# A change to a kernel

A Trainium2 kernel in raw Bass. Each change is traced through the code before it is run; then its result is given, and at the end why.

## The inputs

From the reference program:

~~~python
D_MODEL = 1024
BATCH = 1
SEQ = 256
DEPTH = 2
DEC_BATCH = 8
DEC_SEQ = 8
PAST_LEN = 2048
PAGE_SIZE = 128
CHUNK = 128
D_A = D_MODEL // 2
CH_A = 128
G_A = D_A // CH_A
D_B = D_MODEL // 2
EXPAND_B = 128
H_B = D_B // EXPAND_B
DK_B = EXPAND_B
DV_B = D_B // H_B
HGRN_CHUNK = 64
SPLITS = [D_A, D_A, D_B, D_B, D_B, D_B, D_MODEL, D_MODEL]
IN_COLS = sum(SPLITS)
D_FF = ((8 * D_MODEL // 3 + 127) // 128) * 128
N_EXPERTS = 8
TOP_K = 2
N_DENSE = (DEPTH + 1) // 2
N_MOE = DEPTH // 2
EPS = 1e-6
kernel_name = "gmlp_hgrn2_gated_hybrid_step"
_drawn_inputs = setup_inputs
def setup_inputs(seed: int = 0) -> dict:
    key = jax.random.key(seed)
    ks = jax.random.split(key, 24)
    f32 = jnp.float32
    def nrm(k, shape, scale):
        return jax.random.normal(k, shape, f32) * scale
    def gain(k, shape):
        return 1.0 + 0.05 * jax.random.normal(k, shape, f32)
    return {
        "x_prompt": nrm(ks[0], (BATCH, SEQ, D_MODEL), 1.0),
        "x_sample": nrm(ks[1], (DEC_BATCH, DEC_SEQ, D_MODEL), 1.0),
        "state_hgrn": nrm(ks[2], (DEPTH, DEC_BATCH, H_B, DK_B, DV_B), 0.5),
        "norm_mix_g": gain(ks[3], (DEPTH, D_MODEL)),
        "w_in": nrm(ks[4], (DEPTH, D_MODEL, IN_COLS), D_MODEL ** -0.5),
        "ln_v_g": gain(ks[5], (DEPTH, D_A)),
        "ln_v_b": nrm(ks[6], (DEPTH, D_A), 0.02),
        "w_spatial": nrm(ks[7], (DEPTH, G_A, CHUNK, CHUNK), CHUNK ** -0.5),
        "b_spatial": gain(ks[8], (DEPTH, G_A, CHUNK)),
        "lower_bounds": nrm(ks[9], (DEPTH, D_B), 0.5),
        "hgrn_norm_g": gain(ks[10], (DEPTH, D_B)),
        "w_branch_a": nrm(ks[11], (DEPTH, D_A, D_MODEL), D_A ** -0.5),
        "w_branch_b": nrm(ks[12], (DEPTH, D_B, D_MODEL), D_B ** -0.5),
        "w_out": nrm(ks[13], (DEPTH, D_MODEL, D_MODEL), D_MODEL ** -0.5),
        "norm_ffn_g": gain(ks[14], (DEPTH, D_MODEL)),
        "dense_w_gate": nrm(ks[15], (N_DENSE, D_MODEL, D_FF), D_MODEL ** -0.5),
        "dense_w_up": nrm(ks[16], (N_DENSE, D_MODEL, D_FF), D_MODEL ** -0.5),
        "dense_w_down": nrm(ks[17], (N_DENSE, D_FF, D_MODEL), D_FF ** -0.5),
        "router_w": nrm(ks[18], (N_MOE, D_MODEL, N_EXPERTS), D_MODEL ** -0.5),
        "moe_w_gate": nrm(ks[19], (N_MOE, N_EXPERTS, D_MODEL, D_FF), D_MODEL ** -0.5),
        "moe_w_up": nrm(ks[20], (N_MOE, N_EXPERTS, D_MODEL, D_FF), D_MODEL ** -0.5),
        "moe_w_down": nrm(ks[21], (N_MOE, N_EXPERTS, D_FF, D_MODEL), D_FF ** -0.5),
        "final_norm_g": gain(ks[22], (D_MODEL,)),
    }
def setup_inputs(seed=0):
    import zlib
    import numpy as np
    out = dict(_drawn_inputs(seed))
    spreads = {}
    factors = {}
    for name, (base, spread) in spreads.items():
        noise = np.random.default_rng([zlib.crc32(name.encode()), seed]).standard_normal(out[name].shape)
        drawn = base * np.exp(spread * noise) if base else spread * noise
        out[name] = __import__('jax').numpy.asarray(drawn.astype(out[name].dtype))
    for name, factor in factors.items():
        out[name] = (out[name] * factor).astype(out[name].dtype)
    return out
~~~

## The kernel

This version passes the check below. Parts that the changes do not touch are left out, as marked.

~~~python
import concourse.bass as bass
from concourse import mybir
from contextlib import ExitStack
def hybrid_trunk_program(nc, A, OUT):
    F = mybir.dt.float32
    R = mybir.dt.float32r
    I32 = mybir.dt.int32
    U32 = mybir.dt.uint32
    ALU = mybir.AluOpType
    ACT = mybir.ActivationFunctionType
    D = A["x_prompt"].shape[2]
    TP = A["x_prompt"].shape[1]
    NSEQ, LS = A["x_sample"].shape[0], A["x_sample"].shape[1]
    T = TP + NSEQ * LS
    LAYERS = A["w_in"].shape[0]
    KD = D // 128
    DA = A["ln_v_g"].shape[1]
    H = DA // 128
# ... lines 19 to 24 left out
    CH = 64
    NPC = TP // CH
    PAIRS = TP // 128
    EPS = 1e-6
    LEVELS = [32, 16, 8, 4, 2, 1]
# ... lines 30 to 43 left out
    def rows(w, k0, kt, c0, cols):
        return w[k0 * 128:(k0 + kt) * 128, c0:c0 + cols].rearrange("(k p) n -> p k n", p=128)
# ... lines 46 to 70 left out
    for L in range(LAYERS):
# ... lines 72 to 98 left out
    ECH = []
    for j, (c0, cols) in enumerate(groups):
        for s in ("gate", "up"):
            kt = CHUNK // cols
            for part in range(KD // kt):
                ECH.append((s, j, part, part * kt, kt, c0, cols))
# ... lines 105 to 112 left out
    at = [-(-nc.sbuf_base // 32) * 32]
    def place(name, shape, dt=F, offset=None):
        size = 4
        for s in shape[1:]:
            size *= s
        if offset is None:
            offset = at[0]
            at[0] += -(-size // 32) * 32
        return nc.alloc_sbuf_tensor_at(name, shape, dt, offset=offset)
# ... lines 122 to 128 left out
    xh = place("moving_high", [128, KD, T], R)
    xl_at = at[0]
    xl = place("moving_low", [128, KD, T], R)
    ident = place("identity", [128, 128])
# ... lines 133 to 139 stand in the diff
    HROWS = HS * LS
    hmask = place("half_sequence_mask", [64, HS])
    hmask2 = place("half_sequence_mask_upper", [64, HS])
    iota1 = place("iota_from_one", [128, 128])
# ... lines 144 to 162 left out
    el = place("chunk_decay", [128, H, NPC + NSEQ])
# ... lines 164 to 171 left out
    full = place("more_blocks", [128, NMORE + 1], I32)
    items = place("block_items", [128, NMORE], I32)
    fullf = place("more_blocks_f", [128, 3, NMORE])
    rw = place("router", [128, KD, NE])
    region = at[0]
    def later(name, shape, dt, offset):
        return place(name, shape, dt, offset)
    W5 = 4 * H * T
    ahi = later("a_high", [128, H, T], R, region)
    alo = later("a_low", [128, H, T], R, region + W5)
    gb = later("gate_b", [128, KD, T], F, region)
    o = region + 2 * W5
    u = later("u_or_out_gate", [128, H, T], F, o); o += W5
    V = later("value", [128, NT, DA], F, o); o += 4 * NT * DA
# ... lines 186 to 193 stand in the diff
    E = later("level_decay", [128, H, T], F, o); o += W5
    Q = later("query", [128, H, T], F, o); o += W5
    k_at = o
    K = later("key", [128, H, T], F, o); o += W5
# ... lines 198 to 201 left out
    QE = later("query_decayed", [128, H, T], F, o); o += W5
    assert o <= nc.sbuf_usable_end, (o, nc.sbuf_usable_end)
    S12 = later("state_1_2", [128, 2, H, 128], F, e_at)
    S34 = later("state_3_4", [128, 2, H, 128], F, z_at)
# ... lines 206 to 211 left out
    rh = later("scaled_high", [128, KD, T], R, region)
    rl = later("scaled_low", [128, KD, T], R, region + 2 * W5)
    fh = later("hidden_high", [128, KF, T], R, region)
    fl = later("hidden_low", [128, KF, T], R, region + 4 * KF * T)
    o = region + 8 * KF * T
# ... lines 217 to 219 left out
    o = region
# ... lines 221 to 226 left out
    pick_t = later("pick_turned", [128, T], R, region + 4 * NT * D)
    yh = later("last_out_high", [128, D], R, region + 4 * NT * D + 4 * T)
    yl = later("last_out_low", [128, D], R, region + 4 * NT * D + 4 * T + 4 * D)
# ... lines 230 to 258 left out
    bank = [ctx.enter_context(nc.psum_tensor(f"bank{i}", [128, 512], F)) for i in range(8)]
# ... lines 260 to 328 left out
    score_ready = sem("score_ready")
    upd_psum = sem("state_update_psum")
    state_ready = sem("state_ready")
    o_psum = sem("out_psum")
    o_ready = sem("out_ready")
# ... lines 334 to 411 left out
    def group_tiles(j):
        c0, cols = groups[j]
        return range(c0 // 128, (c0 + cols) // 128)
# ... lines 415 to 418 left out
        more = eng.value_load(full[0:1, bass.ds(n, 1)], min_val=0, max_val=1)
# ... lines 420 to 431 left out
    def base(L):
# ... lines 433 to 435 left out
    NLEV = len(LEVELS)
# ... lines 437 to 439 left out
    GATES_AT, KEYS_AT, SUMS_AT, DECAYS_AT, DIAGONAL_AT, TURN_AT, SCORES_AT, LN_AT, MIX_AT = 2, 3, 4, 5, 6, 7, 7, 6, 10
    STATES_AT, OUT_AT, SAMPLE_AT, ONORM_AT, B_AT = 14, 15, 16, 20, 21
    def score_groups(lv):
        return 2 if lv <= LS // 2 else 1
    NSCORE = sum(score_groups(lv) for lv in [0] + LEVELS)
    def score_count(L, li):
        return NSCORE * L + sum(score_groups(lv) for lv in ([0] + LEVELS)[:li])
    def halves(X, lv, n):
        v = X[:, :, 0:n].rearrange("p h (b c) -> p h b c", c=2 * lv)
        return v[:, :, :, 0:lv], v[:, :, :, lv:2 * lv], v[:, :, :, lv - 1:lv].broadcast_to([128, H, n // (2 * lv), lv])
    def tokens_of(lv):
        return T if lv <= LS // 2 else TP
    P_MIX, P_FFN, P_LB, P_HG = 0, LAYERS * KD, 2 * LAYERS * KD, 2 * LAYERS * KD + LAYERS * H
    block = ctx.enter_context(nc.Block())
    @block.sync
    def _(sp):
        sp.dma_start(xt[:, 0:PAIRS, :], A["x_prompt"][0].rearrange("(t p) d -> p t d", p=128)).then_inc(x_in[0], 16)
        sp.dma_start(xt[0:64, PAIRS, :], A["x_sample"].rearrange("b j d -> (b j) d")).then_inc(x_in[1], 16)
# ... lines 458 to 460 left out
        for c, (src, kt, cols) in enumerate(chunks):
            for half in range(2):
                p = 2 * c + half
                ks = slice(half * (kt // 2), (half + 1) * (kt // 2))
# ... lines 465 to 468 left out
        def load_expert(item, e):
            for i, (kind, j, part, k0, kt, c0, cols) in enumerate(ECH):
                for half in range(2):
                    p = 2 * i + half
                    sp.wait_ge(low_done, 2 * NEC * item + (2 * NDENSE + p - RING + 1))
                    sp.dma_start(raw[:, p % RING, 0:kt // 2 * cols].rearrange("p (k n) -> p k n", n=cols),
                                 rows(A["moe_w_" + kind][0, e], k0 + half * (kt // 2), kt // 2, c0, cols)).then_inc(
# ... lines 476 to 479 left out
        for n, t in enumerate(ENDS):
            sp.wait_ge(fout_ready, n + 1)
            if t < PAIRS:
# ... lines 483 to 487 left out
    def _(pool):
        links = [0]
        def link(ins):
            links[0] += 1
            ins.then_inc(pool_link, 1)
            pool.wait_ge(pool_link, links[0])
# ... lines 494 to 501 left out
        nc.gpsimd.affine_select(out=ident[:], in_=ident[:], compare_op=ALU.not_equal, fill=1.0, base=0,
                                pattern=[[-1, 128]], channel_multiplier=1).then_inc(first_ready, 1)
        pool.wait_ge(first_ready, 3)
        link(nc.gpsimd.affine_select(out=upper[:], in_=ones[:], compare_op=ALU.is_ge, fill=0.0, base=0,
                                     pattern=[[1, 128]], channel_multiplier=-1))
        link(nc.gpsimd.iota(iota[:], pattern=[[1, 128]], base=0, channel_multiplier=0,
                            allow_small_or_imprecise_dtypes=True))
        link(nc.gpsimd.iota(iota1[:], pattern=[[1, 128]], base=1, channel_multiplier=0,
                            allow_small_or_imprecise_dtypes=True))
        link(nc.gpsimd.iota(own_row[:], pattern=[[0, 1]], base=T, channel_multiplier=1,
# ... lines 512 to 528 stand in the diff
        link(nc.gpsimd.memset(bmask[:], 1.0))
        link(nc.gpsimd.affine_select(out=bmask[:], in_=bmask[:], compare_op=ALU.is_ge, fill=0.0, base=0,
                                     pattern=[[-LS, NSEQ]], channel_multiplier=1))
        link(nc.gpsimd.affine_select(out=bmask[:], in_=bmask[:], compare_op=ALU.is_ge, fill=0.0, base=LS - 1,
                                     pattern=[[LS, NSEQ]], channel_multiplier=-1))
        for m, row0 in ((hmask, 0), (hmask2, HROWS)):
            link(nc.gpsimd.memset(m[:], 1.0))
            link(nc.gpsimd.affine_select(out=m[:], in_=m[:], compare_op=ALU.is_ge, fill=0.0, base=-row0,
                                         pattern=[[-LS, HS]], channel_multiplier=1))
            link(nc.gpsimd.affine_select(out=m[:], in_=m[:], compare_op=ALU.is_ge, fill=0.0, base=row0 + LS - 1,
                                         pattern=[[LS, HS]], channel_multiplier=-1))
        link(nc.gpsimd.tensor_tensor(hmask[:], hmask[:], hmask2[:], ALU.add))
        nc.gpsimd.tensor_copy(r8[:].rearrange("p (b t) -> p b t", t=LS),
                              ident[0:LS, 0:LS].unsqueeze(1).broadcast_to([LS, NSEQ, LS])).then_inc(consts_ready, 1)
        def load_s0(L, hd):
            pool.dma_start(s0[hd][:], A["state_hgrn"][L, :, hd].rearrange("b p v -> p b v")).then_inc(s0_in[hd], 16)
        def spread_values(L, hd):
            values = V[0:64, PAIRS, 128 * hd:128 * hd + 128]
            nc.gpsimd.tensor_tensor(vex[:], values.unsqueeze(1).broadcast_to([64, HS, 128]),
                                    hmask[:].unsqueeze(2).broadcast_to([64, HS, 128]), ALU.mult).then_inc(vex_ready, 1)
# ... lines 549 to 551 left out
        for L in range(LAYERS):
            pool.wait_ge(layer_in, 64 * (L + 1))
            pool.wait_ge(vn_ready, NT * (L + 1))
            pool.dma_start(OUT["v_rows"][L].rearrange("b j c -> (b j) c"), vn[0:64, PAIRS, :]).then_inc(vrow_out, 16)
# ... lines 556 to 559 left out
            pool.wait_ge(act_emptied, tile[(L, "value", NT - 1)][3])
            spread_values(L, 0)
            pool.wait_ge(mix_psum, H * (L + 1))
            pool.wait_ge(vrow_out, 16 * (L + 1))
            load_s0(L, 1)
            pool.wait_ge(state_ready, NPC * (L + 1))
            pool.dma_start(OUT["prompt_state"][L, 0].rearrange("h p v -> p h v"), S34[:, 1]).then_inc(pstate_out, 16)
            pool.wait_ge(o_psum, H * (L + 1))
            load_s0(L, 2)
            load_s0(L, 3)
            for hd in range(H):
                if hd + 1 < H:
                    pool.wait_ge(su_psum, H * L + hd + 1)
                    spread_values(L, hd + 1)
                pool.wait_ge(s0_ready, H * L + hd + 1)
# ... lines 575 to 586 left out
        pool.dma_start(HN[0:TP, 0:HALF].rearrange("(t p) d -> p t d", p=128), hn[:, 0:PAIRS, 0:HALF]).then_inc(hn_first, 16)
        pool.dma_start(HN[TP:T, 0:HALF], hn[0:64, PAIRS, 0:HALF]).then_inc(hn_first, 16)
# ... lines 589 to 596 left out
        pool.dma_start(SUM[0:TP].rearrange("(t p) d -> p t d", p=128), acc[:, 0:PAIRS, :]).then_inc(y_added, 16)
        pool.dma_start(SUM[TP:T], acc[0:64, PAIRS, :]).then_inc(y_added, 16)
# ... lines 599 to 621 left out
    def _(act):
        links = [0]
        fn = nc.scalar.activation
        def link(ins):
            links[0] += 1
            ins.then_inc(act_link, 1)
            act.wait_ge(act_link, links[0])
        def split_high(c, half):
# ... lines 630 to 634 left out
            fn(whi[:, p % RING, 0:n], raw[:, p % RING, 0:n], ACT.Copy).then_inc(high_done, 1)
# ... lines 636 to 647 left out
        def scaled_high_part(n, j):
            act.wait_ge(scaled_ready, KD * (n - 1) + j + 1)
            fn(scaled_operands(n)[0][:, j, :], xn[:, j, :], ACT.Copy).then_inc(scaled_high, 1)
        def norm(n, parts=True, after_root=None, midway=None):
# ... lines 652 to 657 left out
            if parts:
                for j in range(KD):
                    if midway and j == KD // 2:
                        midway()
                    if n == 2:
                        act.wait_ge(pe_mark, mark_after[2 * base(n // 2) + j // (KD // 2)])
                    act.wait_ge(xn_ready, KD * n + j + 1)
                    fn(xh[:, j, :], xn[:, j, :], ACT.Copy).then_inc(xh_ready, 1)
        def empties(L, sec, j, out, f, psz=128, cols=T, scale=1.0):
# ... lines 667 to 669 left out
        def normed_rows(hf_):
            for t, (_, sz) in enumerate(TOK):
                act.wait_ge(hn_psum, NT * hf_ + t + 1)
                fn(hn[0:sz, t, 512 * hf_:512 * hf_ + 512], bank[4 + t][0:sz, :], ACT.Copy).then_inc(y_ready, 1)
        nc.scalar.preload_act_table(ACT.Sqrt)
        act.wait_ge(first_ready, 3)
        for j in range(KD):
            square(0, j)
            if j % 2:
                fn(h[:, j, :], bank[j % 4][:, 0:T], ACT.Copy).then_inc(h_odd, 1)
# ... lines 680 to 688 left out
        for L in range(LAYERS):
            if L:
                norm(2 * L)
            for i, (sec, part) in enumerate(MIX):
                c = base(L) + i
                split_high(c + AHEAD, 0)
                if SAMPLE_AT < i <= SAMPLE_AT + H:
# ... lines 696 to 699 left out
                    fn(sq[:, hd % 2, :], Q[:, hd], ACT.Square).then_inc(osq_ready, 1)
                if i == B_AT:
                    for hd in range(H):
                        act.wait_ge(b_ready, H * L + hd + 1)
                        fn(bhi[:, hd], Q[:, hd], ACT.Copy).then_inc(b_high, 1)
                if sec == "forget":
                    for j in (2 * part, 2 * part + 1):
                        empties(L, sec, j, G[:, j, :], ACT.Copy)
                elif sec == "q":
                    for j in (2 * part, 2 * part + 1):
                        empties(L, sec, j, Q[:, j, :], ACT.Silu)
                elif sec == "value" and part == 1:
                    for j, (_, sz) in enumerate(TOK):
                        empties(L, sec, j, V[0:sz, j, :], ACT.Copy, sz, DA)
# ... lines 714 to 771 left out
                if i == KEYS_AT:
# ... lines 773 to 775 left out
                    else:
# ... lines 777 to 781 left out
                        link(fn(QE[:], Z[:], ACT.Abs))
                        link(fn(QE[:], QE[:], ACT.Exp, scale=-1.0))
                        fn(QE[:], QE[:], ACT.Ln, bias=1.0).then_inc(softplus_b, 1)
                if i == TURN_AT:
                    for j, (_, sz) in enumerate(TOK):
                        act.wait_ge(kdt_psum, NT * L + j + 1)
                        fn(kdt[0:sz, j, :], bank[4 + j][0:sz, :], ACT.Copy).then_inc(kdt_ready, 1)
                if SCORES_AT <= i + 1 < SCORES_AT + NLEV:
                    li = i + 1 - SCORES_AT
                    n = tokens_of(LEVELS[li])
                    act.wait_ge(lev_diff, NLEV * L + li + 1)
                    fn(E[:, :, 0:n], E[:, :, 0:n], ACT.Exp).then_inc(lev_exp, 1)
                if MIX_AT <= i < MIX_AT + H:
                    g = i - MIX_AT
                    act.wait_ge(a_ready, H * L + g + 1)
                    fn(ahi[:, g], u[:, g], ACT.Copy).then_inc(a_high, 1)
                if i == OUT_AT:
                    for hd in range(H):
                        act.wait_ge(o_psum, H * L + hd + 1)
                        fn(Q[:, hd, :], bank[4 + hd][:, 0:T], ACT.Copy).then_inc(o_ready, 1)
                if i == ONORM_AT:
                    act.wait_ge(ostat_psum, H * (L + 1))
                    sums = bank[7][:, 0:H * NT].rearrange("p (h t) -> p h t", t=NT)
                    fn(orc[:], sums, ACT.Sqrt, bias=eps_t[:], scale=1.0 / 128).then_inc(oroot_ready, 1)
                if sec == "branch_b":
                    for j in range(4 * part, 4 * part + 4):
                        act.wait_ge(merged_ready, KD * L + j + 1)
                        fn(xh[:, j, :], xn[:, j, :], ACT.Copy, scale=0.5).then_inc(merged_high, 1)
            if L % 2 == 0:
# ... lines 811 to 815 left out
                for i, (sec, part) in enumerate(FFN):
                    c = first_chunk[(L, "gate")] + i
                    split_high(c + AHEAD, 0)
                    if sec == "gate":
                        if part:
                            act.wait_ge(dve_emptied, tile[(L, "up", 2 * part - 1)][3])
                        for j in (0, 1):
                            empties(L, sec, 2 * part + j, sg[:, j, :], ACT.Silu if part else ACT.Copy)
# ... lines 824 to 835 left out
                    if sec == "up":
                        for j in (0, 1):
                            act.wait_ge(dve_emptied, tile[(L, "up", 2 * part + j)][3])
                            fn(fh[:, 2 * part + j, :], hf[:, j, :], ACT.Copy).then_inc(hid_high, 1)
        normed_rows(1)
        act.wait_ge(y_ready, NO)
        act.dma_start(HN[0:TP, 512:D].rearrange("(t p) d -> p t d", p=128), hn[:, 0:PAIRS, 512:D]).then_inc(hn_out, 16)
        act.dma_start(HN[TP:T, 512:D], hn[0:64, PAIRS, 512:D]).then_inc(hn_out, 16)
# ... lines 844 to 847 left out
        for n, (t, hf_) in enumerate(OUTS):
            act.wait_ge(sum_psum, n + 1)
            fn(acc[0:TOK[t][1], t, 512 * hf_:512 * hf_ + 512], bank[ROW_BANK[n % 3]][0:TOK[t][1], :], ACT.Copy).then_inc(
# ... lines 851 to 854 left out
        def expert_in_high(item):
            for hh in range(2):
                act.wait_ge(xg_psum, 2 * item + hh + 1)
                fn(xeh[:, 4 * hh:4 * hh + 4, :], bank[hh][:], ACT.Copy).then_inc(xg_high, 1)
        def hidden_high(item, j):
            ts = group_tiles(j)
            act.wait_ge(het_psum, NG * item + j + 1)
            fn(heh[:, ts[0]:ts[-1] + 1, :], bank[4 + j % 2][:, 0:128 * len(ts)], ACT.Copy).then_inc(heh_ready, 1)
        def high_of(item, i, half):
# ... lines 864 to 867 left out
            fn(whi[:, p % RING, 0:n], raw[:, p % RING, 0:n], ACT.Copy).then_inc(high_done, 1)
        def chunk(item, i, last, ahead):
# ... lines 870 to 890 left out
            if kind == "down" and j == PICK_AT and not ahead:
# ... lines 892 to 895 left out
                fn(pick_t[:], bank[0][:, 0:T], ACT.Copy).then_inc(pickt_ready, 1)
            if i == NEC - 1 and not ahead:
                act.wait_ge(kept, item + 1)
                for hh in range(2):
# ... lines 900 to 903 left out
                    fn(yh[:, 512 * hh:512 * hh + 512], bank[DOWN_BANK + hh][:], ACT.Copy, scale=gate_s[:, 0:1]).then_inc(
                        y_ready, 1)
            if i == NEC - 1 and ahead:
                act.wait_ge(pe_mark, 2 * NEC * item + (MB + 2 * NEC))
                act.wait_ge(kept, item + 1)
                for hh in range(2):
                    fn(Y[:, 512 * hh:512 * hh + 512], bank[DOWN_BANK + hh][:], ACT.Copy, scale=gate_s[:, 0:1]).then_inc(
# ... lines 911 to 934 left out
    def _(dve):
        links = [0]
        v = nc.vector
        def link(ins):
            links[0] += 1
            ins.then_inc(dve_link, 1)
            dve.wait_ge(dve_link, links[0])
# ... lines 942 to 1011 left out
        link(v.scalar_tensor_tensor(out=lbt[:, 1], in0=lbt[:, 0], scalar=0.0, in1=lbt[:, 4], op0=ALU.min,
                                    op1=ALU.subtract))
        v.tensor_tensor(lbt[:, 2], lbt[:, 1], lbt[:, 0], ALU.subtract).then_inc(lb_ready, 1)
        for L in range(LAYERS):
            if L:
                norm(2 * L)
            def b_low_part(hd, L=L):
                dve.wait_ge(b_high, H * L + hd + 1)
                v.tensor_tensor(blo[:, hd], Q[:, hd], bhi[:, hd].bitcast(F), ALU.subtract).then_inc(b_low, 1)
# ... lines 1021 to 1024 left out
            for i, (sec, part) in enumerate(MIX):
# ... lines 1026 to 1068 left out
                if i == SUMS_AT:
                    dve.wait_ge(logsig_ready, L + 1)
                    if L:
                        dve.wait_ge(softplus_b, L)
                        dve.wait_ge(bound_arg, L)
                        link(v.scalar_tensor_tensor(out=Z[:], in0=Z[:], scalar=0.0, in1=QE[:], op0=ALU.max, op1=ALU.add))
# ... lines 1075 to 1078 left out
                if i == DECAYS_AT:
                    dve.wait_ge(cum_ready, H * (L + 1))
                    link(v.tensor_tensor(Z[:, :, 0:TP].rearrange("p h (c t) -> p h c t", t=CH),
                                         G[:, :, CH - 1:TP:CH].unsqueeze(3).broadcast_to([128, H, NPC, CH]),
                                         G[:, :, 0:TP].rearrange("p h (c t) -> p h c t", t=CH), ALU.subtract))
                    v.tensor_tensor(Z[:, :, TP:T].rearrange("p h (c t) -> p h c t", t=LS),
                                    G[:, :, TP + LS - 1:T:LS].unsqueeze(3).broadcast_to([128, H, NSEQ, LS]),
                                    G[:, :, TP:T].rearrange("p h (c t) -> p h c t", t=LS),
                                    ALU.subtract).then_inc(gap_ready, 1)
                    dve.wait_ge(expg_ready, L + 1)
                    link(v.tensor_copy(el[:, :, 0:NPC], E[:, :, CH - 1:TP:CH]))
                    link(v.tensor_copy(el[:, :, NPC:], E[:, :, TP + LS - 1:T:LS]))
                    dve.wait_ge(act_emptied, tile[(L, "q", H - 1)][3])
                    v.tensor_tensor(QE[:], Q[:], E[:], ALU.mult).then_inc(qdec_ready, 1)
# ... lines 1093 to 1097 left out
                    link(v.memset(sc[:], 0.0))
                    link(v.memset(scs[:], 0.0))
                if i == B_AT:
                    dve.wait_ge(s0_out[0], 16 * (L + 1))
                    for hd in range(H):
                        dve.wait_ge(ospread_psum, H * L + hd + 1)
                        link(v.tensor_tensor(Q[:, hd], Q[:, hd], bank[4 + hd][:, 0:T], ALU.mult))
                        dve.wait_ge(act_emptied, tile[(L, "out_gate", hd)][3])
                        v.scalar_tensor_tensor(out=Q[:, hd], in0=Q[:, hd],
# ... lines 1107 to 1116 left out
                if i == 0:
                    dve.wait_ge(wst_psum, L + 1)
                    dve.wait_ge(consts_ready, 1)
                    v.tensor_tensor(wst[:], bank[7][:].rearrange("p (g t) -> p g t", g=H),
                                    upper[:].unsqueeze(1).broadcast_to([128, H, 128]), ALU.mult).then_inc(wst_ready, 1)
                if i == 2:
                    dve.wait_ge(wsd_psum, L + 1)
                    for g in range(H):
                        ins = v.tensor_tensor(wsd[:, g].rearrange("p (b t) -> p b t", t=LS),
                                              bank[7][0:64, 64 * g:64 * g + 64].rearrange("p (b t) -> p b t", t=LS),
                                              bmask[:].unsqueeze(2).broadcast_to([64, NSEQ, LS]), ALU.mult)
                        ins.then_inc(wsd_ready, 1)
                if SCORES_AT <= i < SCORES_AT + NLEV:
                    li = i - SCORES_AT
                    n = tokens_of(LEVELS[li])
                    ea, eb, _ = halves(E, LEVELS[li], n)
                    za, zb, _ = halves(Z, LEVELS[li], n)
                    ka, _, _ = halves(K, LEVELS[li], n)
                    _, qb, _ = halves(Q, LEVELS[li], n)
                    dve.wait_ge(lev_exp, NLEV * L + li + 1)
                    if li == 0:
                        dve.wait_ge(kdt_psum, NT * (L + 1))
                    else:
                        dve.wait_ge(score_psum, score_count(L, li + 1))
                    v.tensor_tensor(za, ka, ea, ALU.mult)
                    v.tensor_tensor(zb, qb, eb, ALU.mult).then_inc(lev_prod, 1)
                if SCORES_AT <= i + 1 < SCORES_AT + NLEV:
                    li = i + 1 - SCORES_AT
                    n = tokens_of(LEVELS[li])
                    ga, gb2, ref = halves(G, LEVELS[li], n)
                    ea, eb, _ = halves(E, LEVELS[li], n)
                    if li == 0:
                        dve.wait_ge(qdec_ready, L + 1)
                    else:
                        dve.wait_ge(lev_prod, NLEV * L + li)
                    v.tensor_tensor(ea, ref, ga, ALU.subtract)
                    v.tensor_tensor(eb, gb2, ref, ALU.subtract).then_inc(lev_diff, 1)
                if i == DIAGONAL_AT or SCORES_AT < i <= SCORES_AT + NLEV:
                    li = max(0, i - SCORES_AT)
                    k = score_count(L, li)
                    lv = ([0] + LEVELS)[li]
# ... lines 1158 to 1169 stand in the diff
                                          bank[6][0:64, 0:64 * H].rearrange("p (h t) -> p h t", h=H)).then_inc(
                                              score_ready, 1)
                if i == LN_AT:
                    for j, (_, sz) in enumerate(TOK):
# ... lines 1174 to 1186 left out
                if MIX_AT <= i < MIX_AT + H:
# ... lines 1188 to 1192 left out
                    link(v.tensor_tensor(t1[:, 0:TP].rearrange("p (c t) -> p c t", t=128),
                                         b[:, 0:TP].rearrange("p (c t) -> p c t", t=128),
                                         bsp[:, g].unsqueeze(1).broadcast_to([128, PAIRS, 128]), ALU.add))
                    link(v.tensor_tensor(t1[:, TP:T].rearrange("p (c t) -> p c t", t=LS),
                                         b[:, TP:T].rearrange("p (c t) -> p c t", t=LS),
                                         bsp[:, g, 0:LS].unsqueeze(1).broadcast_to([128, NSEQ, LS]), ALU.add))
# ... lines 1199 to 1201 left out
                if i == STATES_AT:
                    for n in range(NPC):
                        dve.wait_ge(upd_psum, NPC * L + n + 1)
                        dst = (S12 if n < 2 else S34)[:, n % 2]
# ... lines 1206 to 1208 left out
                        dve.wait_ge(state_ready, NPC * L + n)
                        src = (S12 if n - 1 < 2 else S34)[:, (n - 1) % 2]
                        for hd in range(H):
                            ins = v.scalar_tensor_tensor(out=dst[:, hd], in0=src[:, hd], scalar=el[:, hd, n:n + 1],
                                                         in1=bank[4 + n][:, 128 * hd:128 * hd + 128],
                                                         op0=ALU.mult, op1=ALU.add)
                        ins.then_inc(state_ready, 1)
                if SAMPLE_AT <= i < SAMPLE_AT + H:
                    hd = i - SAMPLE_AT
                    dve.wait_ge(so_psum, H * L + hd + 1)
                    dve.wait_ge(o_ready, H * L + hd + 1)
                    link(v.tensor_tensor(Q[:, hd, TP:T], Q[:, hd, TP:T], bank[6][:, 0:64], ALU.add))
                    dve.wait_ge(su_psum, H * L + hd + 1)
                    st = s0[hd]
                    for b in range(NSEQ):
                        ins = v.scalar_tensor_tensor(out=st[:, b], in0=st[:, b], scalar=el[:, hd, NPC + b:NPC + b + 1],
                                                     in1=bank[4 + b // 4][:, 128 * (b % 4):128 * (b % 4) + 128],
                                                     op0=ALU.mult, op1=ALU.add)
# ... lines 1227 to 1271 left out
        row = iota[:, 0:NE].unsqueeze(1).broadcast_to([128, NT, NE])
        link(v.tensor_tensor(m1[:], row, topf[:, :, 0:1].broadcast_to([128, NT, NE]), ALU.is_equal))
        link(v.tensor_tensor(m2[:], row, topf[:, :, 1:2].broadcast_to([128, NT, NE]), ALU.is_equal))
# ... lines 1275 to 1281 left out
        def gates():
# ... lines 1283 to 1287 left out
            v.tensor_copy(pair[:, :, 2:3], rcol[:].unsqueeze(2))
# ... lines 1289 to 1294 left out
            link(v.tensor_tensor(m1[:], m1[:], g1[:, 2].unsqueeze(2).broadcast_to([128, NT, NE]), ALU.mult))
            link(v.tensor_tensor(m2[:], m2[:], g1[:, 3].unsqueeze(2).broadcast_to([128, NT, NE]), ALU.mult))
# ... lines 1297 to 1302 left out
        def choose(item, e, shifts=1):
# ... lines 1304 to 1307 left out
            v.tensor_tensor(pair[:, :, 0:1], tok_back[:].unsqueeze(2), slot[:, :, bass.ds(e, 1)], ALU.subtract)
            v.tensor_tensor(pick[:], iota1[:].unsqueeze(1).broadcast_to([128, NT, CAP]),
                            slot[:, :, bass.ds(e, 1)].broadcast_to([128, NT, CAP]), ALU.is_equal).then_inc(pick_ready, 1)
# ... lines 1311 to 1358 left out
        def chunk(item, i, last, ahead, e=None):
            if i + AHEAD < last:
                low_of(item, i + AHEAD, 0)
            kind, j, c0, cols = ECH[i][0], ECH[i][1], ECH[i][5], ECH[i][6]
# ... lines 1363 to 1440 left out
    def _(pe):
        mm = nc.tensor.matmul
# ... lines 1443 to 1447 left out
        def products(L, sec, c, tiles, first, last, mh, ml, k0=0, ready=None, between=None):
# ... lines 1449 to 1566 left out
        def router_products(ks):
            pe.wait_ge(router_in, 16)
            for k in ks:
                pe.wait_ge(xn_ready, KD * (2 * LAYERS - 1) + k + 1)
                for t, (t0, sz) in enumerate(TOK):
                    ins = mm(bank[7][0:sz, NE * t:NE * t + NE], xn[:, k, t0:t0 + sz], rw[:, k, :], start=k + t == 0,
                             stop=k == KD - 1 and t == NT - 1, skip_group_check=True)
# ... lines 1574 to 1584 left out
        for L in range(LAYERS):
            ns = 2 * L
            def spread_out(L=L):
                pe.wait_ge(orinv_ready, L + 1)
                for hd in range(H):
                    for t, (t0, sz) in enumerate(TOK):
                        r = slice(STAT[t][1], 128)
                        ins = mm(bank[4 + hd][:, t0:t0 + sz], orc[r, hd, t:t + 1].broadcast_to([sz, 128]),
                                 ident[r, r], start=True, stop=True)
                    ins.then_inc(ospread_psum, 1)
            for i, (sec, part) in enumerate(MIX):
                c = base(L) + i
# ... lines 1597 to 1627 left out
                if i == 2:
                    pe.wait_ge(wst_ready, L + 1)
                    pe.wait_ge(consts_ready, 1)
                    for g in range(H):
                        ins = mm(bank[7][0:64, 64 * g:64 * g + 64], r8[:],
                                 wst[0:LS, g, 0:LS].unsqueeze(1).broadcast_to([LS, NSEQ, LS]), start=True, stop=True)
                    ins.then_inc(wsd_psum, 1)
                if i == TURN_AT:
                    pe.wait_ge(kdec_ready, L + 1)
                    pe.wait_ge(score_ready, score_count(L, 1))
# ... lines 1638 to 1642 left out
                if i == DIAGONAL_AT or SCORES_AT < i <= SCORES_AT + NLEV:
                    li = max(0, i - SCORES_AT)
                    if li == 0:
                        pe.wait_ge(act_emptied, tile[(L, "q", H - 1)][3])
                        pe.wait_ge(key_ready, L + 1)
                        lhs, rhs = K, Q
                    else:
                        pe.wait_ge(kdt_ready, NT * (L + 1))
                        pe.wait_ge(lev_prod, NLEV * L + li)
                        pe.wait_ge(score_ready, score_count(L, li))
                        lhs, rhs = Z, Z
                    lv = ([0] + LEVELS)[li]
                    for p in range(PAIRS):
                        for hd in range(H):
                            n = CH * (H * p + hd)
                            for c0 in (0, CH):
                                ts = slice(128 * p + c0, 128 * p + c0 + CH)
                                ins = mm(bank[4][c0:c0 + CH, n:n + CH], lhs[:, hd, ts], rhs[:, hd, ts],
                                         start=True, stop=True)
                    ins.then_inc(score_psum, 1)
                    if lv <= LS // 2:
                        for hd in range(H):
                            ins = mm(bank[6][0:64, 64 * hd:64 * hd + 64], lhs[:, hd, TP:T], rhs[:, hd, TP:T],
                                     start=True, stop=True)
                        ins.then_inc(score_psum, 1)
                if MIX_AT <= i < MIX_AT + H:
# ... lines 1669 to 1674 left out
                    for t, (t0, sz) in enumerate(TOK):
                        w = wst[:, g, :] if t < PAIRS else wsd[:, g, :]
                        ins = mm(bank[7][:, t0:t0 + sz], vn[0:sz, t, 128 * g:128 * g + 128], w, start=True, stop=True)
                    ins.then_inc(mix_psum, 1)
                if i == STATES_AT:
                    pe.wait_ge(score_ready, NSCORE * (L + 1))
                    pe.wait_ge(a_ready, H * (L + 1))
                    for p in range(PAIRS):
                        for hd in range(H):
                            cs = slice(128 * hd, 128 * hd + 128)
                            for c in (0, 1):
                                ps = slice(CH * c, CH * c + CH)
                                ins = mm(bank[4 + 2 * p + c][:, cs], kdt[ps, p, cs], V[ps, p, cs], start=True, stop=True)
                                if hd == H - 1:
# ... lines 1689 to 1699 stand in the diff
                        mm(b[:, TP:T], V[0:64, PAIRS, cs], scs[:, hd, :], start=False, stop=True).then_inc(o_psum, 1)
                if SAMPLE_AT <= i < SAMPLE_AT + H:
                    hd = i - SAMPLE_AT
                    cs = slice(128 * hd, 128 * hd + 128)
                    st = s0[hd]
                    pe.wait_ge(s0_in[hd], 16 * (L + 1))
                    if hd:
                        pe.wait_ge(s0_ready, H * L + hd)
                    else:
                        pe.wait_ge(o_ready, H * (L + 1))
                    for b in range(NSEQ):
                        for c0 in (0, CH):
                            ins = mm(bank[6][c0:c0 + CH, LS * b:LS * b + LS], st[:, b, c0:c0 + CH],
                                     QE[:, hd, TP + LS * b:TP + LS * b + LS], start=True, stop=True)
                    ins.then_inc(so_psum, 1)
                    pe.wait_ge(vex_ready, H * L + hd + 1)
                    for n in range(0, HS, 2):
                        for b in (0, 1):
                            bs = slice(HROWS * b, HROWS * b + HROWS)
                            ins = mm(bank[4 + b][:, 128 * n:128 * n + 256], kdt[bs, PAIRS, cs], vex[bs, n:n + 2, :],
# ... lines 1720 to 1747 left out
        mm(bank[0][:, 0:NT * NE], upper[:], mk[:].rearrange("p t e -> p (t e)"), start=True, stop=False,
           skip_group_check=True)
        for q in range(NT - 1):
            ins = mm(bank[0][:, NE * (q + 1):NT * NE].rearrange("p (t e) -> p t e", e=NE), ones[:],
                     mk[:, q:q + 1, :].broadcast_to([128, NT - 1 - q, NE]), start=False, stop=q == NT - 2,
                     skip_group_check=True)
# ... lines 1754 to 1789 left out
        def chunk(item, i, ahead):
            kind, j, part, k0, kt, c0, cols = ECH[i]
# ... lines 1792 to 1795 left out
            for half in range(2):
# ... lines 1797 to 1800 left out
                for q in range(kt // 2):
                    kk = k0 + half * (kt // 2) + q
                    if kind == "down":
                        if kk % 4 == 0:
                            pe.wait_ge(hel_ready, NG * item + (kk // 4 + 1))
                        for hh in range(2):
                            w = slice(q * cols + 512 * hh, q * cols + 512 * hh + 512)
# ... lines 1808 to 1813 left out
                    else:
# ... lines 1815 to 1817 left out
                        w = slice(q * cols, (q + 1) * cols)
# ... lines 1819 to 1881 left out
    arrays, ins, outs = {}, {}, {}
    for name, a in inputs.items():
        arrays["in_" + name] = np.ascontiguousarray(a)
        ins[name] = nc.dram_tensor("in_" + name, a.shape, mybir.dt.float32, kind="ExternalInput").ap()
# ... lines 1886 to 1890 left out
~~~

## The check

Each version is built for the chip and then run in the instruction-level simulator with its race detector on. The run must end, and the outputs must be finite and agree with the reference within bounds. A version can fail by a data race, a semaphore race, a deadlock, NaN or inf, wrong values, a read of memory that it has not written, or a refusal by the build. The simulator fills memory that was never written with NaN and refuses most reads of bytes that still belong to an earlier tile.

## Change 1, to the kernel above

~~~diff
--- before.py
+++ after.py
@@ -133,7 +133,7 @@
     ones = place("ones", [128, 128])
     upper = place("upper_ones", [128, 128])
     iota = place("iota_row", [128, 128])
-    lmask = place("level_masks", [128, len(LEVELS) + 1, 128], I32)
+    lmask = place("level_masks", [128, len(LEVELS) + 1, CH], I32)
     smask = place("scan_keep", [128, T])
     bmask = place("sequence_mask", [64, NSEQ])
     HS = NSEQ // 2
@@ -186,8 +186,9 @@
     vn_at = o
     vn = later("v_normed", [128, NT, DA], F, o)
     o += 4 * NT * DA
-    sc = later("scores", [128, PAIRS, H, 128], F, o)
-    scs = later("scores_sample", [64, H, 64], F, o + 4 * PAIRS * H * 128); o += 4 * PAIRS * H * 128 + 4 * H * 64
+    sc = later("scores", [128, PAIRS, H, CH], F, o)
+    scs = later("scores_sample", [64, H, 64], F, o + 4 * PAIRS * H * CH); o += 4 * PAIRS * H * CH + 4 * H * 64
+    wide_masks = later("level_masks_wide", [128, len(LEVELS) + 1, 128], I32, region)
     z_at = o
     Z = later("level_product", [128, H, T], F, o); o += W5
     e_at = o
@@ -512,17 +513,20 @@
                             allow_small_or_imprecise_dtypes=True))
         link(nc.gpsimd.iota(tok_back[:], pattern=[[128, NT]], base=1 - T, channel_multiplier=1,
                             allow_small_or_imprecise_dtypes=True))
-        link(nc.gpsimd.memset(lmask[:], 0))
-        link(nc.gpsimd.affine_select(out=lmask[:, 0, :], in_=lmask[:, 0, :], compare_op=ALU.not_equal, fill=1.0, base=0,
+        link(nc.gpsimd.memset(wide_masks[:], 0))
+        link(nc.gpsimd.affine_select(out=wide_masks[:, 0, :], in_=wide_masks[:, 0, :], compare_op=ALU.not_equal, fill=1.0, base=0,
                                      pattern=[[-1, 128]], channel_multiplier=1))
         for n, lv in enumerate(LEVELS):
-            v = lmask[:, n + 1, :].rearrange("p (b c) -> p b c", c=2 * lv)
+            v = wide_masks[:, n + 1, :].rearrange("p (b c) -> p b c", c=2 * lv)
             nb = 128 // (2 * lv)
             link(nc.gpsimd.memset(v[:, :, lv:2 * lv], 1))
             link(nc.gpsimd.affine_select(out=v, in_=v, compare_op=ALU.is_ge, fill=0.0, base=0,
                                          pattern=[[-2 * lv, nb], [0, 2 * lv]], channel_multiplier=1))
             link(nc.gpsimd.affine_select(out=v, in_=v, compare_op=ALU.is_ge, fill=0.0, base=lv - 1,
                                          pattern=[[2 * lv, nb], [0, 2 * lv]], channel_multiplier=-1))
+        for c0 in (0, CH):
+            cs = slice(c0, c0 + CH)
+            link(nc.gpsimd.tensor_copy(lmask[cs], wide_masks[cs, :, cs]))
         link(nc.gpsimd.memset(smask[:], 1.0))
         link(nc.gpsimd.memset(smask[:, 0:TP:CH], 0.0))
         link(nc.gpsimd.memset(smask[:, TP:T:LS], 0.0))
@@ -1158,12 +1162,9 @@
                     dve.wait_ge(score_psum, k + 1)
                     if li:
                         dve.wait_ge(score_ready, score_count(L, li))
-                    for c0 in (0, CH):
-                        cs = slice(c0, c0 + CH)
-                        ins = v.copy_predicated(sc[cs].rearrange("s p h t -> s (p h) t")[:, :, cs],
-                                                lmask[cs, li, cs].unsqueeze(1).broadcast_to([CH, PAIRS * H, CH]),
-                                                bank[4][cs, :].rearrange("s (q t) -> s q t", t=CH))
-                    ins.then_inc(score_ready, 1)
+                    v.copy_predicated(sc[:].rearrange("s p h t -> s (p h) t"),
+                                      lmask[:, li, :].unsqueeze(1).broadcast_to([128, PAIRS * H, CH]),
+                                      bank[4][:].rearrange("s (q t) -> s q t", t=CH)).then_inc(score_ready, 1)
                     if lv <= LS // 2:
                         dve.wait_ge(score_psum, k + 2)
                         v.copy_predicated(scs[:], lmask[0:64, li, 0:64].unsqueeze(1).broadcast_to([64, H, 64]),
@@ -1689,11 +1690,15 @@
                                     ins.then_inc(upd_psum, 1)
                 if i == OUT_AT:
                     pe.wait_ge(state_ready, NPC * (L + 1))
+                    for p in range(PAIRS):
+                        for n in range(2 * H):
+                            hd, c0 = (n // 2 + H // 2 * (n % 2)) % H, CH * (n % 2)
+                            ps = slice(c0, c0 + CH)
+                            mm(bank[4 + hd][:, 128 * p + c0:128 * p + c0 + CH], V[ps, p, 128 * hd:128 * hd + 128],
+                               sc[ps, p, hd, :], start=p == 0 and n < H, stop=False, skip_group_check=True)
                     for hd in range(H):
                         b = bank[4 + hd]
                         cs = slice(128 * hd, 128 * hd + 128)
-                        for p in range(PAIRS):
-                            mm(b[:, 128 * p:128 * p + 128], V[:, p, cs], sc[:, p, hd, :], start=p == 0, stop=False)
                         for n in range(1, NPC):
                             S = (S12 if n - 1 < 2 else S34)[:, (n - 1) % 2]
                             mm(b[:, CH * n:CH * n + CH], S[:, hd], QE[:, hd, CH * n:CH * n + CH], start=False, stop=False)
~~~

### Trace

1. The diff, hunk by hunk.
 - `lmask` changes from [128, 7, 128] to [128, 7, 64] I32, which is 1792 bytes less per partition.
 - `sc` changes from [128, 2, 4, 128] to [128, 2, 4, 64], `scs` follows it, and the new `wide_masks` [128, 7, 128] I32 lies at `region`.
 - The Pool setup builds `wide_masks`, then makes two `tensor_copy` calls into `lmask`.
 - The DVE uses one `copy_predicated` over 128 partitions in place of two over 64, with one `score_ready` increment.
 - On the PE at `OUT_AT`, eight K=128 matmuls become sixteen K=64 ones on banks 4 to 7.

2. Sizes. H = 512/128 = 4, T = 256 + 64 = 320, PAIRS = 2, CH = 64 and NPC = 4. `sc` goes from 4096 to 2048 bytes. Its size term in `scs` and in `o` is the same `4 * PAIRS * H * CH`, so `scs` starts just after it. `z_at` and `e_at` move down with `o`. `S34` takes 4096 bytes in the 5120 of `Z`, and `S12` takes 4096 in the 5120 of `E`. Nothing printed grows, so the assert on `o` only gets easier.

3. Does `wide_masks` share bytes with something live? It takes 7 * 128 * 4 = 3584 bytes from `region`. `ahi` takes 5120 bytes there, so among the mixer buffers only `ahi` and `gb` overlap it. `rh` and `fh` are written later. The first `ahi` write is `fn(ahi[:, g], u[:, g], ACT.Copy)` after `act.wait_ge(a_ready, ...)`. That count comes from the DVE's work at i >= `MIX_AT` = 10. The DVE passed `dve.wait_ge(consts_ready, 1)` at i = 0, and `consts_ready` is set by the Pool's r8 copy, after every linked Pool instruction. So the last read of `wide_masks` precedes the first write of `ahi`. `gb` shares the bytes of both `ahi` and `alo`; its writer is in left-out lines, but it must already follow the use of those operands.

4. The placement of `xt`, which `sp.dma_start(xt[:, 0:PAIRS, :], ...)` fills at once, is left out, as are the other buffers of lines 206 to 211 and 217 to 226. Were `xt` at `region`, the masks would race with that load. No printed line says so, and this stays an open risk. The same holds for any left-out alias at `vn_at` that counted on the old length of `sc`.

5. Pool mask construction. Each `link` waits for its own instruction before the next is issued, so no Q7 core runs ahead. `memset(wide_masks[:], 0)` writes every byte before the selects. For n = 0, lv = 32, the view is [128, 2, 64]; for n = 5, lv = 1, it is [128, 64, 2]. The row width is still 128, so the patterns hold.

6. The two copies. For c0 = 0, `lmask[0:64]` [64, 7, 64] takes `wide_masks[0:64, :, 0:64]`. For c0 = 64, `lmask[64:128]` takes `wide_masks[64:128, :, 64:128]`. Shapes and dtype agree, 0 and 1 survive any fp32 path, and both sides are SBUF. Every element of `lmask` is written. The sample mask `lmask[0:64, li, 0:64]` comes from the first copy and has its old values.

7. Readers of `lmask`. The first is the DVE at `DIAGONAL_AT` = 6, after `consts_ready` at i = 0. That orders the copies before the read.

8. The merged `copy_predicated`. The output is [128, 8, 64], the mask broadcasts to [128, 8, 64], and `bank[4][:]` viewed as q by t is [128, 8, 64]. The PE wrote `bank[4][c0:c0 + CH, n:n + CH]` with n = 64 * (4p + hd), so q = 4p + hd, which is the output's (p h). For p = 1, hd = 3, n = 448 and q = 7. All partitions of all 512 columns are written by the sixteen matmuls before `score_psum`. The two SBUF operands both start at partition 0, and the only PSUM tensor is the data.

9. The counts on `score_ready`. Formerly only the second half's `ins` incremented; now the single instruction does. That is still one per prompt group plus one per sample group, so `NSCORE` holds. With LS = 8, levels 0, 4, 2 and 1 have two groups and 32, 16, 8 have one: 11. The increment now covers both halves. The memset of `sc` at `DECAYS_AT` is linked and covers the smaller tensor in full.

10. `OUT_AT`, bank order for p = 0 as (n, head, c0): (0,0,0), (1,2,64), (2,1,0), (3,3,64), (4,2,0), (5,0,64), (6,3,0), (7,1,64). Every head appears once with c0 = 0 and once with 64. Is some bank visited before its start? n = 0..3 visit heads 0, 2, 1, 3, each for the first time, with start true. n = 4..7 revisit with start false on other columns, whose bits the first visit cleared, so they overwrite. The Trainium skill's PSUM page states this idiom. p = 1 has no start and writes columns 128..255 the same way.

11. Is the value sum unchanged? For head 0, p = 1, c0 = 64, output columns 192..255 take `V[64:128, 1, 0:128]` against `sc[64:128, 1, 0, :]`. The old `sc` held zero in the cross blocks, since only the diagonal blocks were copied over the memset. Dropping those terms changes nothing. The state terms for n = 1..3 then accumulate on set bits, and columns 256..319 are first written by the `scs` product with clear bits.

12. Row tiles. K = 64 at partitions 0 and 64 gives two row tiles, and the skill's PSUM page warns that different row tiles writing one bank at once collide. Neighbours n = 0 and 1 use banks 4 and 6; 2 and 3 use 5 and 7; 4 and 5 use 6 and 4; 6 and 7 use 7 and 5. Bank 6 is used by n = 1 (rows 64) and n = 4 (rows 0). n = 4 needs row tile 0 after n = 2, and the TensorE page states that matmuls start and complete in program order. n = 4 also follows n = 3, which needs row tile 64 after n = 1. So n = 1 has streamed by then. At the turn to p = 1, n = 0 on bank 4 follows n = 5 with 6 and 7 between, the same spacing. The following K = 128 matmuls occupy both row tiles, so they queue behind both.

13. Waits at `OUT_AT`. `pe.wait_ge(state_ready, NPC * (L + 1))` stands before the new loops, so the DVE has read banks 4..7. `score_ready` was awaited at `STATES_AT`. The final `stop=True` matmul carries `o_psum` per head; in-order completion covers the earlier ones.

14. The new matmuls carry `skip_group_check`, while the later accumulating ones do not. The old code already accumulated into columns that no start had named, such as p = 1. How the builder treats the mixture is not printed and cannot carry a verdict.

15. Weighing. No printed line gives a wrong value, a missing order or a count mismatch. The riskiest new access is the two row tiles sharing banks 4 to 7, closed by the rotation `(n // 2 + H // 2 * (n % 2)) % H`. Next is `wide_masks` over `ahi`, closed by `dve.wait_ge(consts_ready, 1)`. The residue is the unseen placement of early buffers at `region`. A pass is forecast.

Verdict before the run: it passes the check (chance of passing: 80 in 100).

### Result

The version failed with a data race.

~~~text
PsumBankConflict: PSUM bank conflict (core 0): PE WRITE(bank6) and the earlier PE WRITE(bank6) both use PSUM bank 6, partitions 0-31, and nothing orders them: the earlier instruction is PE instruction #991 and engine PE is only synchronized with PE instructions through #941. PSUM collision: two Tensor Engine matmuls from different row tiles (stationary operands at SBUF partitions 64 and 0, tiling mode 64x128) write the same PSUM bank quadrant (partitions 0-127 and 0-127) without ordering. The PE array runs different row tiles of one tiling mode concurrently; on trn2 this is NRT error 1004 (PSUM_COLLISION) at 4 or more fp32 columns per matmul and silently wrong sums at 1-2 columns.
Prior Instruction I-7947 :  PE Matmult out=[dt.float32@bank6_set+64:[[512, 128], [1, 64]]] in=[dt.float32@scores_100_set+32896:[[512, 64], [1, 64]], dt.float32@value_98_set+98560:[[1536, 64], [1, 128]]] start_tensor_calc=True stop_tensor_calc=False tile_size=(64, 128) tile_position=(64, 0) 
Current Instruction I-7950 :  PE Matmult out=[dt.float32@bank6_set:[[512, 128], [1, 64]]] in=[dt.float32@scores_100_set+128:[[512, 64], [1, 64]], dt.float32@value_98_set+256:[[1536, 64], [1, 128]]] start_tensor_calc=False stop_tensor_calc=False tile_size=(64, 128) tile_position=(0, 0) 
~~~

## Trying a fix

The message names two TensorE writes to bank 6 at `OUT_AT`, both p = 0, head 2. The earlier is n = 1, operands at partition 64, columns 64 to 127; the later is n = 4, partition 0, columns 0 to 63. PE is synchronized with its own instructions only through #941; the earlier write is #991. The added `ps = slice(c0, c0 + CH)` turns K = 128 into two row tiles per bank. The rotation gives distance, but queue order is no ordering between row tiles. All four banks have this slip. The closing `scs` matmul, row tile 0, also follows row-tile-64 writes in its bank. The repair tried here is a completion wait between the tiles. Running all upper-tile products first lets one wait cover both cases, since everything K = 64 after it at `OUT_AT` uses row tile 0.

~~~diff
--- before.py
+++ after.py
@@ -332,4 +332,5 @@
     state_ready = sem("state_ready")
     o_psum = sem("out_psum")
+    upper_tile_done = sem("upper_tile_done")
     o_ready = sem("out_ready")
     pstate_out = sem("prompt_state_out")
@@ -1691,10 +1692,13 @@
                 if i == OUT_AT:
                     pe.wait_ge(state_ready, NPC * (L + 1))
-                    for p in range(PAIRS):
-                        for n in range(2 * H):
-                            hd, c0 = (n // 2 + H // 2 * (n % 2)) % H, CH * (n % 2)
-                            ps = slice(c0, c0 + CH)
-                            mm(bank[4 + hd][:, 128 * p + c0:128 * p + c0 + CH], V[ps, p, 128 * hd:128 * hd + 128],
-                               sc[ps, p, hd, :], start=p == 0 and n < H, stop=False, skip_group_check=True)
+                    for c0 in (CH, 0):
+                        ps = slice(c0, c0 + CH)
+                        for p in range(PAIRS):
+                            for hd in range(H):
+                                ins = mm(bank[4 + hd][:, 128 * p + c0:128 * p + c0 + CH], V[ps, p, 128 * hd:128 * hd + 128],
+                                         sc[ps, p, hd, :], start=c0 == CH and p == 0, stop=False, skip_group_check=True)
+                        if c0 == CH:
+                            ins.then_inc(upper_tile_done, 1)
+                            pe.wait_ge(upper_tile_done, L + 1)
                     for hd in range(H):
                         b = bank[4 + hd]
~~~

The eight upper-tile products share one row tile, and the wait for L + 1 orders them before every row-tile-0 product and the `scs` one. Each bank still gets one start, on its first product; the other columns have clear bits and are overwritten once. One semaphore is added, with one increment per layer. The remaining risks are the unprinted handling of `skip_group_check` beside checked matmuls, and a conflict between tiling modes; the latter has precedent in the old K = 128 to K = 64 sequence. Chance of passing: 84 in 100.

The patched version stopped with an error in the simulator.

~~~text
RuntimeError: I-7963: start=False matmul into bank4 outside an open accumulation group in that PSUM bank (none started, already stopped, or the data belongs to another group): missing start=True?
~~~

### A second try, on top of the first

The race is no longer reported, and the run now stops at an accumulation fault that it hid. Sixteen K = 64 products precede the state terms, and the first of those, head 0, n = 1, writes bank 4 with start=False and no `skip_group_check`. By the count from I-7947, I-7963 is likely that product, if the new wait takes one number. Bank 4 did get its start, at p = 0, c0 = CH, but that product carries `skip_group_check=True`, so the check evidently opened no group from it. The old K = 128 opener was checked, and checked products to other columns of its bank followed it. Change 1 brought the flag in. The repair must let the real start open the group: drop the flag from the new products. Flagging the later ones instead would loosen the check.

~~~diff
--- before.py
+++ after.py
@@ -1697,5 +1697,5 @@
                             for hd in range(H):
                                 ins = mm(bank[4 + hd][:, 128 * p + c0:128 * p + c0 + CH], V[ps, p, 128 * hd:128 * hd + 128],
-                                         sc[ps, p, hd, :], start=c0 == CH and p == 0, stop=False, skip_group_check=True)
+                                         sc[ps, p, hd, :], start=c0 == CH and p == 0, stop=False)
                         if c0 == CH:
                             ins.then_inc(upper_tile_done, 1)
~~~

Each of banks 4 to 7 is opened by a checked start, continued by checked products, and closed by the `scs` product, as in the old kernel. Columns outside the opener were accepted there too, and now include columns 0 to 63, below it. Groups in four banks stand open together, which is new here if the check follows more than a bank. The arithmetic and the wait stay as they are. A later race between tiling modes remains a small risk. Chance of passing: 87 in 100.

The patched version passed the check.

The run confirms that neither the race nor the group fault remains; it was not run on a chip. The patch cures the first fault with `upper_tile_done`: each bank's upper-tile writes complete before its lower-tile ones. The second try only takes `skip_group_check=True` off the sixteen new products: no start, stop, operand or order differs from the first try, so it mends what the simulator's group check follows and not what the matmuls compute. The narrow `sc` and the single `copy_predicated` stay. Given up is overlap between the two row tiles, also across different banks. The printed lines show no other place to mend.

## Why change 1 failed

The deciding rule is in the race message and on the Trainium skill's PSUM page: different row tiles may not access one bank at the same time, and software must order them. Disjoint columns do not help. Before the change each prompt product used K = 128 and so had no second row tile to run beside it; the later `scs` product was the only K = 64 one and used row tile 0.

The second fault has its own rule: a checked matmul with start=False needs an open accumulation group in its bank, and a start that carries `skip_group_check=True` did not open one. Taking the flag off the sixteen new products, and changing nothing else, let the next run pass.

On a chip, the skill measures error 1004 for such row-tile writes at 4 or more columns, and these have 64. Whether two matmuls of spacing keep this pair apart in time was not run, so actual harm is unclear.

The trace in hindsight. Step 12 found the exact pair, n = 1 and n = 4 on bank 6, and then dismissed it: "So n = 1 has streamed by then." It treated queueing behind n = 3 as ordering of the PSUM writes. The TensorE page says that matmuls start and complete in program order, but also that different row tiles run concurrently and that each matmul drains after streaming. The PSUM page leaves synchronisation to software, and the failing loop has no wait.

The code showed a safe pattern: `bank[4 + 2 * p + c]` at `STATES_AT` gives the two halves of a pair different banks, as does `bank[4 + b]` in the sample updates. The patched version keeps both halves in one bank and orders them by a wait instead.

Step 14 saw the second fault's place, unchecked products beside checked ones, and set it aside because "How the builder treats the mixture is not printed". Its comparison with the old code missed one difference: the old opener was itself checked.

Step 15 repeated the error of step 12 in calling the rotation the closing line, and its statement that no printed line gives a missing order is false: the added loop itself lacks one. Step 10's start flags and step 9's counts are not contradicted by the runs.

To carry over. When a K = 128 matmul is split into K = 64 halves at partitions 0 and 64, list the bank of each half: two row tiles of one tiling mode that write the same partitions need separate PSUM banks, or a wait or an explicit drain between them. Disjoint columns and a few matmuls in between are not an ordering. If later products of the bank are group-checked, leave the check on at the start that opens their group.
